# A change to a kernel

A Trainium2 kernel in raw Bass. Each change is traced through the code before it is run; then its result is given, and at the end why.

## The inputs

From the reference program:

~~~python
D_MODEL = 2048
BATCH = 1
SEQ = 256
DEPTH = 1
SSM_GROUP = 16
SSM_WIDTH = D_MODEL // 2
SSM_GROUPS = SSM_WIDTH // SSM_GROUP
SSM_STATE = 64
DT_MIN = 0.001
DT_MAX = 0.1
N_HEADS = 16
QK_NOPE = 128
QK_ROPE = 64
V_HEAD = 128
Q_LORA = 512
KV_LORA = 512
ROPE_THETA = 10000.0
BLOCK_Q = 128
N_BRANCHES = 2
GATE_WIDTH = N_BRANCHES * D_MODEL
IN_WIDTH = SSM_WIDTH + Q_LORA + KV_LORA + QK_ROPE + GATE_WIDTH
D_FF = -(-8 * D_MODEL // (3 * 256)) * 256
DEEPNORM_ALPHA = (2.0 * DEPTH) ** 0.25
DEEPNORM_BETA = (8.0 * DEPTH) ** -0.25
LN_EPS = 1e-5
RMS_EPS = 1e-6
kernel_name = "hybrid_s5_mla_gated_deepnorm"
~~~

The reference program's inputs, by name, type and shape:

~~~text
x: float32 [1, 256, 2048]
positions: int32 [1, 256]
w_in: float32 [1, 2048, 6208]
ssm_lambda_re: float32 [1, 64, 64]
ssm_lambda_im: float32 [1, 64, 64]
ssm_log_dt: float32 [1, 64]
ssm_b_re: float32 [1, 64, 64, 16]
ssm_b_im: float32 [1, 64, 64, 16]
ssm_c_re: float32 [1, 64, 16, 64]
ssm_c_im: float32 [1, 64, 16, 64]
ssm_d: float32 [1, 64, 16]
w_glu: float32 [1, 1024, 4096]
q_norm_g: float32 [1, 512]
w_uq: float32 [1, 512, 3072]
kv_norm_g: float32 [1, 512]
w_ukv: float32 [1, 512, 4096]
w_out: float32 [1, 2048, 2048]
ln1_g: float32 [1, 2048]
ln1_b: float32 [1, 2048]
w_ffn_gate: float32 [1, 2048, 5632]
w_ffn_up: float32 [1, 2048, 5632]
w_ffn_down: float32 [1, 5632, 2048]
ln2_g: float32 [1, 2048]
ln2_b: float32 [1, 2048]
~~~

## The kernel

This version passes the check below. Parts that the changes do not touch are left out, as marked.

~~~python
from contextlib import ExitStack
import numpy as np
import concourse.bass as bass
from concourse import mybir
P = 128
TOK = 256
D = 2048
SSM_W, LORA, ROPE, HEADS = 1024, 512, 64, 16
GROUP, STATE = 16, 64
D_FF = 5632
ALPHA = 2.0 ** 0.25
LN_EPS, RMS_EPS = 1e-5, 1e-6
SM_SCALE = 1.0 / (192.0 ** 0.5)
KT = D // P
FT = D_FF // P
UT = SSM_W // P
CT = LORA // P
SLAB = 8 * P
RING = 4
# ... lines 20 to 22 left out
NC = TOK // STEP
# ... lines 24 to 33 left out
FFN_PER, FFN_TURNS = 8, FT // 2
DOWN0 = FFN0 + FFN_PER * FFN_TURNS
DOWN_PER = 22
# ... lines 37 to 42 left out
C_ID, C_MASK, C_T, C_ONES, C_INVF, C_HALFPI, C_RMSEPS, C_LNEPS = 0, 128, 384, 640, 768, 769, 770, 771
# ... lines 44 to 56 left out
POOL_HEAD = (10, 13, 16, 19)
DVE_HEAD = tuple(k for k in range(HEAD_PER) if k != HEAD_HOLE and k not in POOL_HEAD)
N_DVE, N_POOL = len(DVE_HEAD), len(POOL_HEAD)
LO_HEAD = HEAD0
# ... lines 61 to 67 left out
class Steps:
    def __init__(self, eng, sem):
        self.eng, self.sem, self.base, self.n = eng, sem, 0, 0
    def __call__(self, ins):
        ins.then_inc(self.sem, 1)
        self.n += 1
    def wait(self):
        self.eng.wait_ge(self.sem, self.base + self.n)
# ... lines 76 to 81 left out
def build(nc, slabs, x, pos, consts, cols, ssm, ssm_b, ssm_c, ln_rows, out):
    with ExitStack() as ctx:
        def sem(name):
            return ctx.enter_context(nc.semaphore(name))
        base = 16512
        def at(name, off, shape, dt=F32):
            return nc.alloc_sbuf_tensor_at(name, shape, dt, offset=off)
        o = base
        raw = at("raw", o, [P, RING, SLAB]); o += RING * SLAB * 4
        whi = at("whi", o, [P, RING, SLAB], F32R); o += RING * SLAB * 4
# ... lines 92 to 98 stand in the diff
        start = at("start", o, [P, 8]); o += 32
        a0 = o
        xT = at("xT", a0, [P, KT, 2, TOK], F32R)
        rows = at("rows", a0, [P, 2, D])
        gb = at("gb", a0 + 16384, [P, 2, D])
        a1 = a0 + 32768
        cT = at("cT", a1, [P, 2 * CT, 2, TOK], F32R)
        prod = at("prod", a1 + 16384, [P, 4, PT * NC])
        wpad = at("wpad", a1 + 16384, [P, 2, PT, P])
        cosT = at("cosT", a1 + 24576, [P, PT, NC])
        sinT = at("sinT", a1 + 26624, [P, PT, NC])
        states = at("states", a1 + 28672, [P, 2, PT * NC])
        wtmpC = at("wtmpC", a1 + 24576, [P, 4, (STEP - 1) * PT * GROUP])
        mixT = at("mixT", a1, [P, KT, 2, TOK], F32R)
        hT = at("hT", a1, [P, KT, 2, TOK], F32R)
        a2 = a1 + 32768
        kmat = at("kmat", a2, [P, PT, P])
        tmp = at("tmp", a2, [P, 4, TOK])
        a3 = a2 + 4096
        act = at("act", a3, [P, FT, 2, TOK], F32R)
        o = a3
        mla = at("mla", o, [P, KT, TOK])
        xrow = at("xrow", o, [P, 2, D]); o += 16384
# ... lines 122 to 135 left out
        cP = at("cP", o, [P, PAIRS, 2, GROUP]); o += 4096
        prob = at("prob", o, [P, 384]); o += 1536
        probT = at("probT", o, [P, 384]); o += 1536
        ropecs = at("ropecs", o, [P, 2, TOK]); o += 2048
        sp = at("ssm_small", o, [P, 12, PAIRS]); o += 1536
        power = at("power", o, [P, 2, 5, PAIRS]); o += 1280
        d4 = at("d4", o, [P, 4, UT]); o += 128
# ... lines 143 to 148 stand in the diff
        ang = at("ang", a2 + 1024, [P, 3, TOK])
        squares = at("squares", a1 + 24576, [P, 8, TOK])
        rinv = at("rinv", a2, [P, 2, TOK])
# ... lines 152 to 158 stand in the diff
        hi_ready, lo_dve, lo_pool, slab_used = sem("hi_ready"), sem("lo_dve"), sem("lo_pool"), sem("slab_used")
        half_done, row_free = sem("half_done"), sem("row_free")
        tile_free = [sem(f"tile_free{b}") for b in range(2)]
        rope_read, glu_a_read = sem("rope_read"), sem("glu_a_read")
        in_x = [sem(f"in_x{n}") for n in range(4)]
        in_ident, in_cst, in_ssm, in_small, in_rows, in_gb = sem("in_ident"), sem("in_cst"), sem("in_ssm"), sem("in_small"), sem("in_rows"), sem("in_gb")
        out_stored = sem("out_stored")
        dve_step, act_step = sem("dve_step"), sem("act_step")
        xt_psum, xt_hi, xt_lo = sem("xt_psum"), sem("xt_hi"), sem("xt_lo")
        ssm_exp, ssm_phase, ssm_trig = sem("ssm_exp"), sem("ssm_phase"), sem("ssm_trig")
        rope_phase, rope_trig = sem("rope_phase"), sem("rope_trig")
        sq_ready, ss_psum, rms_root, c_ready, c_hi, c_lo = (sem(n) for n in (
            "sq_ready", "ss_psum", "rms_root", "c_ready", "c_hi", "c_lo"))
        phase_ready, trig_ready, bu_psum, rotated, states_ready = (
            sem(n) for n in ("phase_ready", "trig_ready", "bu_psum", "rotated", "states_ready"))
        pad_zero, u_zero, c_zero, k_zero, in_u, in_d, in_y = (sem(n) for n in (
            "pad_zero", "u_zero", "c_zero", "k_zero", "in_u", "in_d", "in_y"))
        b_base, c_base, b_powers, c_powers, wt_psum, wb_ready, k_psum, k_ready, y_psum, y_ready = (sem(n) for n in (
            "b_base", "c_base", "b_powers", "c_powers", "wt_psum", "wb_ready", "k_psum", "k_ready", "y_psum", "y_ready"))
        qk_ready, scores, max_ready, exp_done, prob_ready, pt_psum, pt_copied = (
            sem(n) for n in ("qk_ready", "scores", "max_ready", "exp_done", "prob_ready",
                             "pt_psum", "pt_copied"))
        o_psum, o_read, v_ready = sem("o_psum"), sem("o_read"), sem("v_ready")
        y_act, y_hi, y_lo = sem("y_act"), sem("y_hi"), sem("y_lo")
        glu_tanh, mix_sum, mix_hi, mix_lo = (sem(n) for n in (
            "glu_tanh", "mix_sum", "mix_hi", "mix_lo"))
        var_ready, root_ready, normed, h_psum, h_dve, h_act, h_hi, h_lo, h_rows = (sem(n) for n in (
# ... lines 186 to 193 stand in the diff
        @block.sync
        def _(sy):
            def load(at_dram, s, done, count):
                sy.wait_ge(done, count)
                sy.dma_start(raw[:, s:s + 1, :], slabs[bass.ds(at_dram, 1)].rearrange("a p n -> p a n")
                             ).then_inc(raw_ready[s], 16)
            def skip(s, done, count):
                sy.wait_ge(done, count)
                sy.sem_inc(raw_ready[s], 16)
# ... lines 203 to 205 left out
            def load_x(n):
                cut = slice(n * 512, (n + 1) * 512)
                sy.dma_start(xrow[:, :, cut], x_v[:, :, cut]).then_inc(in_x[n], 16)
            def first_slab(s):
                sy.dma_start(raw[:, s:s + 1, :], slabs[s:s + 1].rearrange("a p n -> p a n")
                             ).then_inc(raw_ready[s], 16)
            sy.dma_start(cst[:, 0:P], consts[:, 0:P]).then_inc(in_ident, 16)
# ... lines 213 to 218 left out
            sy.dma_start(sp[:, 0:3, :], ssm).then_inc(in_ssm, 16)
            sy.dma_start(cst[:, P:C_N], consts[:, P:C_N]).then_inc(in_cst, 16)
# ... lines 221 to 224 left out
            sy.dma_start(bpar[:], ssm_b).then_inc(in_small, 16)
            load(6, 2, lo_dve, 3)
            sy.dma_start(cP[:], ssm_c).then_inc(in_small, 16)
            sy.dma_start(col[:], cols).then_inc(in_small, 16)
            sy.dma_start(posi[:], pos.to_broadcast([P, TOK])).then_inc(in_small, 16)
            for b in range(STEP):
                for q in range(4):
                    sy.dma_start(d4[32 * b:32 * b + 32, q, :], cols[32 * q:32 * q + 32, P_D:P_D + UT]).then_inc(in_d, 16)
# ... lines 233 to 242 left out
            def shift(b):
                return 1 if b < STEP - 1 else 0
            def pieces(n):
                return [(p // 4, p % 4) for p in range(3 * n, 3 * n + 3 if n < 4 else 16)]
            def spread_u(n):
                if n == 0:
                    sy.wait_ge(u_zero, 2)
                    for e in range(2):
                        sy.wait_ge(tile_free[e], FREE0[e])
# ... lines 252 to 255 left out
            def gather_y(m0, m1, n):
                if n == 0:
                    sy.wait_ge(bu_psum, HG)
                    sy.wait_ge(y_ready, m1 + 1)
                for b, q in pieces(n):
                    j = (b + 1) % STEP
                    sy.dma_start(yb[32 * q:32 * q + 32, m0:m1, j, :],
                                 u4[32 * b:32 * b + 32, 4 * m0 + q:4 * m1:4, shift(b):shift(b) + NC]).then_inc(in_y, 16)
            def head_loads(i, spread=False, gather=False):
                for k in range(HEAD_PER):
                    before = k - RING - (RING if k - RING == HEAD_HOLE else 0)
                    if before < 0:
                        done, count = lo_dve, i * N_DVE + (LO_HEAD + before + 1)
                    elif before in POOL_HEAD:
                        done, count = lo_pool, i * N_POOL + (POOL_HEAD.index(before) + 1)
                    else:
                        done, count = lo_dve, i * N_DVE + (LO_HEAD + DVE_HEAD.index(before) + 1)
# ... lines 273 to 284 left out
            def rows_in(i):
                sy.wait_ge(slab_used, GLU0)
# ... lines 287 to 294 left out
            with sy.Fori(2, 4) as i:
# ... lines 296 to 298 left out
            with sy.Fori(0, 4) as i:
                for k in range(4):
                    load(i * 4 + (D_GLU0 + 16) + k, k, *late(i * 4 + (GLU0 + 16) + k))
                sy.dma_start(gb[:, :, bass.ds(i * 512, 512)],
                             ln_rows[0:1, :, bass.ds(i * 512, 512)].to_broadcast([P, 2, 512])).then_inc(in_gb, 16)
            with sy.Fori(0, 8) as i:
# ... lines 305 to 310 left out
            with sy.Fori(1, FFN_TURNS) as i:
                for k in range(FFN_PER):
                    load(i * FFN_PER + (D_FFN0 + k), k % RING, *late(i * FFN_PER + (FFN0 + k)))
            sy.wait_ge(h_rows, 16)
            sy.dma_start(gb[:], ln_rows[1:2].rearrange("a b n -> a (b n)").to_broadcast([P, 2 * D])
                         .rearrange("p (b n) -> p b n", b=2)).then_inc(in_gb, 16)
            with sy.Fori(0, DOWN_PER) as i:
                for k in range(4):
                    load(i * 4 + D_DOWN0 + k, k, *late(i * 4 + (DOWN0 + k)))
# ... lines 320 to 336 stand in the diff
                               ).then_inc(done, 1 + empty_after)
        @block.gpsimd
        def _(po):
            for c in (0, NC):
                nc.gpsimd.memset(u4[:, :, c:c + 1], 0.0).then_inc(u_zero, 1)
            nc.gpsimd.memset(ca[:], 0.0).then_inc(c_zero, 1)
            nc.gpsimd.memset(wpad[:], 0.0).then_inc(pad_zero, 1)
            for i in range(HG):
                if i:
                    po.wait_ge(y_psum, i)
# ... lines 347 to 359 stand in the diff
            def high(i, start, per, k, hole=(), empty=0):
                if k % per in hole:
                    return
                s = (start + k) % RING
                v = i * per + (start + k)
                if isinstance(i, int) and i == 0 and start + k < RING:
                    ac.wait_ge(raw_ready[s], 16)
                else:
                    ac.wait_ge(raw_ready[s], i * (16 * per // RING) + 16 * ((start + k) // RING + 1))
                    ac.wait_ge(slab_used, v - (RING - 1))
                while (k + 1 + empty) % per in hole:
                    empty += 1
                nc.scalar.activation(whi[:, s, :], raw[:, s, :], ACT.Copy).then_inc(hi_ready, 1 + empty)
            for k in range(8):
                ac.wait_ge(xt_psum, k + 1)
                nc.scalar.activation(xT[:, 2 * k:2 * k + 2, 0, :],
                                     ps[:, 2 + k % 6, :].rearrange("p (a t) -> p a t", a=2), ACT.Copy).then_inc(xt_hi, 1)
                if k == 3:
                    high(0, 0, FRONT_PER, 0)
            for k in (1, 2, 3):
                high(0, 0, FRONT_PER, k)
# ... lines 381 to 383 left out
            def front_copy(i, e, slot):
                ac.wait_ge(slab_used, i * 4 + 2 * e + 2)
                nc.scalar.activation(zT[:, bass.ds(slot, 1), :], ps[:, e:e + 1, 0:TOK], ACT.Copy).then_inc(tile_free[e], 1)
            def u_copy(m):
                e = (m + 1) % 2
                ac.wait_ge(slab_used, 2 * m + 20)
                nc.scalar.activation(ustage[:, m, :, :].rearrange("p j k -> p k j"),
                                     ps[:, e, 0:TOK].rearrange("p (k j) -> p k j", j=STEP), ACT.Copy).then_inc(tile_free[e], 1)
# ... lines 392 to 398 left out
            nc.scalar.activation(sp[:, 5, :], theta[:, 0:PAIRS], ACT.Sin, scale=TWO_PI).then_inc(ssm_trig, 1)
            st(nc.scalar.activation(sp[:, 6, :], theta[:, 0:PAIRS], ACT.Abs))
            st.wait()
            nc.scalar.activation(sp[:, 6, :], sp[:, 6, :], ACT.Sin, scale=-TWO_PI,
                                 bias=cst[:, C_HALFPI:C_HALFPI + 1]).then_inc(ssm_trig, 1)
# ... lines 404 to 414 left out
            nc.scalar.activation(ropecs[:, 0, :], ropecs[:, 0, :], ACT.Sin, scale=-1.0,
                                 bias=cst[:, C_HALFPI:C_HALFPI + 1]).then_inc(rope_trig, 1)
# ... lines 417 to 428 left out
            for n in range(2):
                ac.wait_ge(ss_psum, n + 1)
                nc.scalar.activation(rinv[:, n, :], ps[:, SC + n, 0:TOK], ACT.Sqrt, scale=1.0 / LORA,
                                     bias=cst[:, C_RMSEPS:C_RMSEPS + 1]).then_inc(rms_root, 1)
# ... lines 433 to 435 left out
            for m in range(8):
                ac.wait_ge(c_ready, m + 1)
                nc.scalar.activation(cT[:, m, 0, :], zT[:, m, :], ACT.Copy).then_inc(c_hi, 1)
# ... lines 439 to 451 left out
            def trig(n, part):
                if part == 0:
                    ac.wait_ge(phase_ready, n + 1)
                    nc.scalar.activation(sinT[:], cosT[:], ACT.Sin, scale=TWO_PI).then_inc(trig_ready, 1)
# ... lines 456 to 459 left out
                nc.scalar.activation(cosT[:], cosT[:], ACT.Sin, scale=-TWO_PI,
                                     bias=cst[:, C_HALFPI:C_HALFPI + 1]).then_inc(trig_ready, 1)
# ... lines 462 to 464 left out
            def y_high(m):
                ac.wait_ge(y_act, 1 if m < UT - 2 else 2)
                ac.wait_ge(y_psum, HG)
                nc.scalar.activation(yT[:, m, 0, :].rearrange("p (k j) -> p j k", j=STEP), yb[:, m], ACT.Copy).then_inc(y_hi, 1)
            def head_turn(i, last=False):
                def hp(k):
                    high(i, HEAD0, HEAD_PER, k, (HEAD_HOLE,))
                def latent(k, to, h):
                    if h % 2 == 0:
                        ac.wait_ge(half_done, i * 6 + (k + h // 2 + 1))
                    else:
                        ac.wait_ge(slab_used, i * HEAD_PER + (HEAD0 + k + h // 2 + 1))
                    nc.scalar.activation(to[:, h, :], ps[:, h % 2, 0:TOK], ACT.Copy).then_inc(tile_free[h % 2], 1)
# ... lines 478 to 492 left out
                def base():
                    ac.wait_ge(pad_zero, i + 1)
                    for g in range(2):
                        half = slice(64 * g, 64 * g + 64)
# ... lines 497 to 499 left out
                    for g in range(2):
                        half = slice(64 * g, 64 * g + 64)
# ... lines 502 to 519 left out
                def values_out():
                    for t in range(2):
                        if t == 0:
                            ac.wait_ge(half_done, i * 6 + 6)
                        else:
                            ac.wait_ge(slab_used, i * HEAD_PER + HEAD0 + 8)
                        nc.scalar.activation(vT[:, t, :], ps[:, TP + t, :], ACT.Copy).then_inc(v_ready, 1)
# ... lines 527 to 571 left out
            def gate_tanh(i, e):
                ac.wait_ge(slab_used, i * GLU_PER + (GLU0 + 2 * e + 2))
                nc.scalar.activation(tmpB[:, e, :], ps[:, 2 * e + 1, 0:TOK], ACT.Tanh, scale=0.5).then_inc(glu_tanh, 1)
            def mix_high(kt, e):
                ac.wait_ge(mix_sum, kt + 1)
                nc.scalar.activation(mixT[:, bass.ds(kt, 1), 0, :], tmpB[:, 4 + e:5 + e, :], ACT.Copy, scale=0.5).then_inc(mix_hi, 1)
# ... lines 578 to 591 left out
            def norm_root(t, count):
                ac.wait_ge(var_ready, count)
                nc.scalar.activation(rstd[:, t:t + 1], moments[:, t, 1:2], ACT.Sqrt, bias=cst[:, C_LNEPS:C_LNEPS + 1]
                                     ).then_inc(root_ready, 1)
# ... lines 596 to 607 left out
            def scale(k):
# ... lines 609 to 611 left out
                nc.scalar.activation(tmp[:, k % 4, :], ps[:, 2 + (k // 2) % 6, (k % 2) * TOK:(k % 2 + 1) * TOK], ACT.Identity,
                                     bias=col[:, P_B1 + k:P_B1 + k + 1], scale=col[:, P_G1 + k:P_G1 + k + 1]
                                     ).then_inc(h_act, 1)
            for k in range(KT):
                if k % 4 < 2:
                    scale(k + 2)
# ... lines 618 to 620 left out
                nc.scalar.activation(hT[:, k, 0, :], tmp[:, k % 4, :], ACT.Copy).then_inc(h_hi, 1)
                if k in (11, 13):
                    high(0, FFN0, FFN_PER, RING + (k - 11) // 2)
            def ffn_turn(i, first):
                for e in range(2):
                    if not (first and e == 0):
                        high(i, FFN0, FFN_PER, 4 * e + RING)
                        high(i, FFN0, FFN_PER, 4 * e + 1 + RING)
                    ac.wait_ge(row_free, i * 4 + 11 + 2 * e)
                    nc.scalar.activation(tmp[:, 1, :], tmp[:, 0, :], ACT.Silu).then_inc(ffn_silu, 1)
                    high(i, FFN0, FFN_PER, 4 * e + 2 + RING)
                    high(i, FFN0, FFN_PER, 4 * e + 3 + RING)
                    ac.wait_ge(ffn_prod, i * 2 + e + 1)
                    nc.scalar.activation(act[:, bass.ds(i * 2 + e, 1), 0, :], tmp[:, 3:4, :], ACT.Copy).then_inc(act_hi, 1)
# ... lines 635 to 650 stand in the diff
            def head_low(i, k):
                if k in POOL_HEAD:
                    pe.wait_ge(lo_pool, i * N_POOL + (POOL_HEAD.index(k) + 1))
                else:
                    pe.wait_ge(lo_dve, i * N_DVE + (LO_HEAD + DVE_HEAD.index(k) + 1))
            def late_low(v):
                pe.wait_ge(lo_dve, v + (LO_GLU - GLU0 + 1))
            def row_bank(m):
                pe.wait_ge(row_free, m + 1)
            def fold_tile(bank, s, b, src, kts, first, last):
                for n, kt in enumerate(kts):
                    hi = whi[:, s, (b + n) * P:(b + n + 1) * P]
                    lo = wlo[:, s, (b + n) * P:(b + n + 1) * P]
                    mm(ps[:, bank, 0:TOK], hi, src[:, kt, 0, :], start=(first and n == 0), stop=False)
                    mm(ps[:, bank, 0:TOK], hi, src[:, kt, 1, :], start=False, stop=False)
                    ins = mm(ps[:, bank, 0:TOK], lo, src[:, kt, 0, :], start=False,
                             stop=(last and n == len(kts) - 1))
                return ins
            def feature_tile(bank, s, b, src, kts, first, last):
                for n, kt in enumerate(kts):
                    hi = whi[:, s, (b + n) * P:(b + n + 1) * P]
                    lo = wlo[:, s, (b + n) * P:(b + n + 1) * P]
                    mm(ps[:, bank, :], hi, src[:, kt].rearrange("p a t -> p (a t)"),
                       start=(first and n == 0), stop=False)
# ... lines 675 to 687 stand in the diff
                pe.wait_ge(in_x[k // 2], 16)
                if k >= 6:
                    pe.wait_ge(xt_lo, k - 5)
                for a in range(2):
                    for t in range(2):
                        kt = 2 * k + a
                        ins = nc.tensor.transpose(ps[:, 2 + k % 6, a * TOK + t * P:a * TOK + (t + 1) * P],
                                                  xrow[:, t, kt * P:(kt + 1) * P], ident)
                ins.then_inc(xt_psum, 1)
            def front_half(i, e, h, empty_after=0):
                pe.wait_ge(lo_dve, i * 4 + (2 * e + h + 1))
                fold_tile(e, 2 * e + h, 0, xT, range(8 * h, 8 * h + 8), h == 0, h == 1
                          ).then_inc(slab_used, 1 + empty_after)
# ... lines 701 to 725 left out
            with pe.Fori(0, HG) as i:
# ... lines 727 to 729 left out
                def latent_tiles(k, n0, n_tiles, src0, extra=0):
                    head_low(i, k)
                    for b in range(n_tiles):
                        evicted(b % 2, n0 + b // 2)
                        ins = fold_tile(b % 2, k % RING, CT * b, cT, range(src0, src0 + CT), True, True)
                        if b < n_tiles - 1:
                            ins.then_inc(half_done, 1)
                    ins.then_inc(slab_used, 1 + extra)
# ... lines 738 to 766 left out
                def y_product():
                    pe.wait_ge(k_ready, i * 10 + 10)
                    pe.wait_ge(states_ready, i * 2 + 2)
                    for n in range(PT):
                        o_ = ps[:, YP, n * NC:(n + 1) * NC]
# ... lines 772 to 776 left out
                def score(h):
# ... lines 778 to 783 left out
                    for q, (c0, n) in enumerate(((0, P), (P, 2 * P))):
                        o_ = ps[:, SC, c0:c0 + n]
# ... lines 786 to 788 left out
                def turn_probs(h):
# ... lines 790 to 794 left out
                    nc.tensor.transpose(ps[:, TP, 2 * P:3 * P], prob[:, 2 * P:3 * P], ident).then_inc(pt_psum, 1)
# ... lines 796 to 803 left out
                def gate_half(n):
# ... lines 805 to 811 left out
                    ins.then_inc(slab_used, 1)
# ... lines 813 to 821 left out
                for h in range(2):
                    head_low(i, 6 + h)
                    for t in range(2):
                        ins = row_tile(TP + t, (6 + h) % RING, t, cT, range(CT + 2 * h, CT + 2 * h + 2), h == 0, h == 1)
                        if h == 1 and t == 0:
                            ins.then_inc(half_done, 1)
                    ins.then_inc(slab_used, 1)
# ... lines 829 to 841 left out
            for half in (0, 1):
                for e in range(2):
# ... lines 844 to 849 left out
                    if half == 1:
                        ins.then_inc(slab_used, 1)
            def glu_tile(i, e):
                late_low(i * GLU_PER + (GLU0 + e))
                fold_tile(e, e, 0, yT, range(UT), True, True).then_inc(slab_used, 1)
# ... lines 855 to 861 left out
            def panel(src, src_ready, n_slabs, slot0, v, low, m):
                def part(k, t):
                    if t == 0:
                        pe.wait_ge(src_ready, 2 * k + 2)
                        low(v + k)
                    if k == 0:
                        row_bank(m + t)
                    ins = row_tile(t, (slot0 + k) % RING, t, src, (2 * k, 2 * k + 1), k == 0, k == n_slabs - 1)
                    if t == 0 and k == n_slabs - 1:
                        ins.then_inc(half_done, 1)
                    if t == 1:
                        ins.then_inc(slab_used, 1)
                for k in range(n_slabs - RING):
                    part(k, 0)
                    part(k, 1)
                for t in range(2):
                    for k in range(n_slabs - RING, n_slabs):
                        part(k, t)
# ... lines 880 to 897 left out
            for k in range(KT):
                h, n = k // 8, k % 8
                if k == 0:
                    for e in range(2):
                        row_bank(8 + e)
                pe.wait_ge(h_lo, k + 1)
                for e in range(2):
                    if n == 0:
                        late_low(FFN0 + 2 * h + e)
                    ins = feature_tile(e, 2 * h + e, n, hT, (k,), k == 0, k == KT - 1)
                    if n == 7:
                        ins.then_inc(slab_used, 1)
            def ffn_tiles(i, e0):
                for e in range(e0, 4):
                    row_bank(i * 4 + (8 + e))
                    for h in range(2):
                        k = 2 * e + h
                        late_low(i * FFN_PER + (FFN0 + k))
                        feature_tile(e % 2, k % RING, 0, hT, range(8 * h, 8 * h + 8), h == 0, h == 1
                                     ).then_inc(slab_used, 1)
# ... lines 918 to 927 stand in the diff
            V = nc.vector
            def front_low(v):
                low_part(ve, V, v, v % RING, lo_dve, FRONT_HOLES if v == HEAD0 - FRONT_HOLES - 1 else 0)
            for k in range(8):
                ve.wait_ge(xt_hi, k + 1)
                V.tensor_tensor(xT[:, 2 * k:2 * k + 2, 1, :], ps[:, 2 + k % 6, :].rearrange("p (a t) -> p a t", a=2),
                                xT[:, 2 * k:2 * k + 2, 0, :].bitcast(F32), ALU.subtract).then_inc(xt_lo, 1)
# ... lines 935 to 940 left out
            def s5_angle():
# ... lines 942 to 945 left out
                st(V.tensor_scalar(w[1], w[0], MAGIC, None, ALU.add)); st.wait()
                st(V.tensor_scalar(w[1], w[1], MAGIC, None, ALU.subtract)); st.wait()
                V.tensor_tensor(theta[:, 0:PAIRS], w[0], w[1], ALU.subtract).then_inc(ssm_phase, 1)
                st(V.tensor_tensor(w[2], re, re, ALU.mult))
                st(V.tensor_tensor(w[3], im, im, ALU.mult)); st.wait()
                st(V.tensor_tensor(w[2], w[2], w[3], ALU.add)); st.wait()
# ... lines 952 to 967 left out
            def s5_powers():
# ... lines 969 to 988 left out
                st(V.tensor_scalar(t[0], theta[:], MAGIC, None, ALU.add)); st.wait()
                st(V.tensor_scalar(t[0], t[0], MAGIC, None, ALU.subtract)); st.wait()
# ... lines 991 to 1006 left out
            def rope_angle():
                st(V.tensor_copy(ang[:, 0, :], posi[:])); st.wait()
                st(V.tensor_scalar(ang[:, 0, :], ang[:, 0, :], cst[:, C_INVF:C_INVF + 1], None, ALU.mult)); st.wait()
                st(V.tensor_scalar(ang[:, 1, :], ang[:, 0, :], INV_2PI, MAGIC, ALU.mult, ALU.add)); st.wait()
                st(V.tensor_scalar(ang[:, 1, :], ang[:, 1, :], MAGIC, None, ALU.subtract)); st.wait()
                for part in (PI_A, PI_B, PI_C):
                    st(V.scalar_tensor_tensor(ang[:, 0, :], ang[:, 1, :], -part, ang[:, 0, :], ALU.mult, ALU.add)); st.wait()
# ... lines 1014 to 1022 left out
            ve.wait_ge(slab_used, 18)
# ... lines 1024 to 1061 left out
            with ve.Fori(0, HG) as i:
# ... lines 1063 to 1076 left out
                def sums(to, from_, ops, signal):
                    st.wait()
                    for g in range(2):
                        half = slice(64 * g, 64 * g + 64)
# ... lines 1081 to 1119 left out
                def recur(n0, n1):
                    if n0 == 0:
                        st.wait()
                    for n in range(n0, n1):
                        a_ = sp[:, 3, bass.ds(i * PT + n, 1)].to_broadcast([P, NC])
                        part = slice(n * NC, (n + 1) * NC)
# ... lines 1126 to 1137 left out
                def y_out():
                    ve.wait_ge(y_psum, i + 1)
                    parts = ((slice(0, P - 32), 1), (slice(P - 32, P), 0))
# ... lines 1141 to 1181 left out
                def head_out(h):
# ... lines 1183 to 1185 left out
                    V.scalar_tensor_tensor(g_, g_, 1.0, ps[:, OP, 0:TOK], ALU.add, ALU.mult).then_inc(o_read, 1)
# ... lines 1187 to 1231 left out
            for m in range(UT):
                ve.wait_ge(y_hi, m + 1)
                V.tensor_tensor(yT[:, m, 1, :].rearrange("p (k j) -> p j k", j=STEP), yb[:, m],
                                yT[:, m, 0, :].rearrange("p (k j) -> p j k", j=STEP).bitcast(F32), ALU.subtract).then_inc(y_lo, 1)
            def mix(kt, e):
# ... lines 1237 to 1240 left out
                st(V.scalar_tensor_tensor(tmpB[:, 3:4, :], gate[:, bass.ds(kt, 1), :], 1.0, tmpB[:, 2:3, :],
                                          ALU.add, ALU.mult)); st.wait()
                V.scalar_tensor_tensor(tmpB[:, 4 + e:5 + e, :], tmpB[:, 3:4, :], 0.5, mla[:, bass.ds(kt, 1), :],
                                       ALU.mult, ALU.add).then_inc(mix_sum, 1)
# ... lines 1245 to 1249 left out
            def late_low(v, s):
                low_part(ve, V, v, s, lo_dve)
            def glu_turn(i, first):
# ... lines 1253 to 1257 left out
                if not first:
# ... lines 1259 to 1267 left out
            with ve.Fori(1, 8) as i:
# ... lines 1269 to 1272 left out
            late_low(OUT0 + 2, 2)
            mix_low(KT - 1, 1)
            late_low(OUT0 + 3, 3)
            def residual(n, t, m, half, v_last):
                if t == 0:
                    ve.wait_ge(half_done, half + 1)
                else:
                    ve.wait_ge(slab_used, v_last + 1)
                r_ = rows[:, t, bass.ds(n * 512, 512)]
# ... lines 1282 to 1290 stand in the diff
            ve.wait_ge(in_rows, 64)
            def out_low(i, k):
                late_low(i * OUT_PER + (OUT0 + RING + k), k % RING)
            def out_residual(i, t):
                residual(i, t, i * 2, i + 6 * HG, i * OUT_PER + OUT0 + OUT_PER - 1)
            with ve.Fori(0, 3) as i:
                st.enter(i, DVE_OUT_STEPS)
# ... lines 1298 to 1308 left out
            def normalise_rows(t):
                for c in range(4):
                    r_ = rows[:, t, c * 512:(c + 1) * 512]
                    V.tensor_scalar(r_, r_, moments[:, t, 0:1], rstd[:, t:t + 1], ALU.subtract, ALU.mult
# ... lines 1313 to 1319 left out
            def scale(k):
# ... lines 1321 to 1326 left out
            def h_low(k):
                ve.wait_ge(h_hi, k + 1)
                V.tensor_tensor(hT[:, k, 1, :], tmp[:, k % 4, :], hT[:, k, 0, :].bitcast(F32), ALU.subtract).then_inc(h_lo, 1)
# ... lines 1330 to 1339 left out
            def ffn_turn(i, first):
                def tile_sum(out_, bank, v):
                    ve.wait_ge(slab_used, v + 1)
                    V.tensor_reduce(out_, ps[:, bank, :].rearrange("p (a t) -> p t a", a=2), mybir.AxisListType.X, ALU.add
                                    ).then_inc(row_free, 1)
                for e in range(2):
# ... lines 1346 to 1357 left out
                    ve.wait_ge(row_free, i * 4 + (12 + 2 * e))
# ... lines 1359 to 1361 left out
                    V.tensor_tensor(act[:, bass.ds(n, 1), 1, :], tmp[:, 3:4, :],
                                    act[:, bass.ds(n, 1), 0, :].bitcast(F32), ALU.subtract).then_inc(act_lo, 1)
                    ve.wait_ge(act_lo, n + 1)
            def h_row(c):
                cut = bass.ds(c * 256, 256)
                r_ = rows[:, :, cut]
                V.tensor_tensor(r_, r_, gb[:, 0:1, cut].to_broadcast([P, 2, 256]), ALU.mult).then_inc(h_rows, 1)
                ve.wait_ge(h_rows, c * 2 + 1)
                V.tensor_tensor(r_, r_, gb[:, 1:2, cut].to_broadcast([P, 2, 256]), ALU.add).then_inc(h_rows, 1)
            ffn_turn(0, True)
            ve.wait_ge(in_gb, 64)
            ve.wait_ge(h_psum, 8)
            with ve.Fori(1, 9) as i:
                h_row(i - 1)
                ffn_turn(i, False)
            with ve.Fori(9, FFN_TURNS) as i:
                ffn_turn(i, False)
            ve.wait_ge(h_rows, 16)
            def down_low(n, k):
# ... lines 1381 to 1408 stand in the diff
    if k >= SLAB:
        return t.reshape(m // P, P, k // SLAB, SLAB).transpose(0, 2, 1, 3).reshape(-1, P, SLAB)
    n = SLAB // k
    return t.reshape(m // P // n, n, P, k).transpose(0, 2, 1, 3).reshape(-1, P, SLAB)
def blocks_for_rows(w):
    return w.reshape(-1, 2, P, 512).transpose(0, 2, 1, 3).reshape(-1, P, SLAB)
def pack_slabs(w_in, w_uq, w_ukv, w_glu, w_out, w_gate, w_up, w_down):
# ... lines 1416 to 1418 left out
    o_gm = o_gs + D
    half = ROPE // 2
    k_rope = w_in[:, o_kr:o_gs]
    parts = [blocks_for_features(np.concatenate([w_in[:, o_q:o_kr], k_rope, k_rope, w_in[:, :SSM_W]], axis=1))]
    uq = w_uq.reshape(LORA, HEADS, P + ROPE)
    ukv = w_ukv.reshape(LORA, HEADS, 2 * P)
    for g in range(HG):
        hs = slice(4 * g, 4 * g + 4)
        parts.append(blocks_for_features(uq[:, hs, :P].reshape(LORA, 512)))
        parts.append(blocks_for_features(ukv[:, hs, :P].reshape(LORA, 512)))
        parts.append(blocks_for_features(np.concatenate([uq[:, hs, P:P + half].reshape(LORA, P),
                                                         uq[:, hs, P + half:].reshape(LORA, P)], axis=1)))
        parts.append(blocks_for_rows(ukv[:, hs, P:].reshape(LORA, 512)))
        parts.append(blocks_for_features(w_in[:, o_gm + 512 * g:o_gm + 512 * (g + 1)]))
        parts.append(blocks_for_features(w_in[:, o_gs + 512 * g:o_gs + 512 * (g + 1)]))
# ... lines 1434 to 1442 left out
    return np.concatenate(parts, axis=0)
# ... lines 1444 to 1487 left out
~~~

## The check

Each version is built for the chip and then run in the instruction-level simulator with its race detector on. The run must end, and the outputs must be finite and agree with the reference within bounds. A version can fail by a data race, a semaphore race, a deadlock, NaN or inf, wrong values, a read of memory that it has not written, or a refusal by the build. The simulator fills memory that was never written with NaN and refuses most reads of bytes that still belong to an earlier tile.

## Change 1, to the kernel above

~~~diff
--- before.py
+++ after.py
@@ -92,7 +92,7 @@
         wlo = at("wlo", o, [P, RING, SLAB], F32R); o += RING * SLAB * 4
         cst = at("cst", o, [P, C_N]); o += 3104
         col = at("col", o, [P, P_N]); o += 192
-        stats = at("stats", o, [P, 2, 4, 6]); o += 192
+        stats = at("stats", o, [P, 2, 5, 6]); o += 256
         moments = at("moments", o, [P, 2, 2]); o += 32
         rstd = at("rstd", o, [P, 2]); o += 32
         sm = at("sm", o, [P, 8]); o += 32
@@ -143,6 +143,10 @@
         vT = at("vT", o, [P, 2, 4 * P]); o += 4096
         qr = at("qr", o, [P, 2, TOK]); o += 2048
         assert o <= a3 + FT * 2 * TOK * 4 and a3 + FT * 2 * TOK * 4 + 4 * PAIRS <= nc.sbuf_usable_end
+        lnrow = at("lnrow", a1, [P, D], F32R)
+        scol, scol_r = at("scol", a2, [P, 2, P]), at("scol_r", a2, [P, 2, P], F32R)
+        srow = at("srow", a2 + 1024, [P, 2, P], F32R)
+        rdiag = at("rdiag", a2 + 2048, [P, 2, P])
         bpar = at("bpar", a1, [P, 2, PAIRS, GROUP])
         bprod = at("bprod", a1 + 4096, [P, 4, PAIRS * GROUP])
         posi = at("posi", a2, [P, TOK], I32)
@@ -152,7 +156,6 @@
         theta = at("theta", a3 + FT * 2 * TOK * 4, [P, PAIRS])
         ps = ctx.enter_context(nc.psum_tensor("ps", [P, 8, 512], F32))
         GEMM, BU, YP, SC, TP, OP = 0, 2, 4, 5, 6, 7
-        OUT_CUT = ((0, 512, 1024), (0, 768, 1536))
         ident = cst[:, C_ID:C_ID + P]
         tvals = cst[:, C_T:C_T + TOK]
         raw_ready = [sem(f"raw_ready{s}") for s in range(RING)]
@@ -186,8 +189,8 @@
             "var_ready", "root_ready", "normed", "h_psum", "h_dve", "h_act", "h_hi", "h_lo", "h_rows"))
         ffn_silu, ffn_prod, act_hi, act_lo, out_ready = (sem(n) for n in (
             "ffn_silu", "ffn_prod", "act_hi", "act_lo", "out_ready"))
-        shift_ready, out_normed, out_scaled, out_ready_pool = (sem(n) for n in (
-            "shift_ready", "out_normed", "out_scaled", "out_ready_pool"))
+        lnrow_hi, lnrow_lo, split_done, s_ready, s_psum, s_copied, diag_ready, x_psum, out_act = (sem(n) for n in (
+            "lnrow_hi", "lnrow_lo", "split_done", "s_ready", "s_psum", "s_copied", "diag_ready", "x_psum", "out_act"))
         def blocks(a):
             return a[:].rearrange("p c n (b g x) -> p c n b g x", b=STEP, g=2)
         block = ctx.enter_context(nc.Block())
@@ -320,17 +323,21 @@
             out_v = out.rearrange("(t p) d -> p t d", p=P)
             def store(t, c0, c1):
                 sy.dma_start(out_v[:, t, c0:c1], rows[:, t, c0:c1]).then_inc(out_stored, 16)
-            for t, (c0, c1, c2) in enumerate(OUT_CUT):
-                sy.wait_ge(out_ready, 2 * t + 1)
-                store(t, c0, c1)
-                if t == 0:
-                    sy.wait_ge(out_ready, 2)
-                    store(0, c1, c2)
-                sy.wait_ge(out_ready_pool, t + 1)
-                store(t, c2, D)
-            sy.wait_ge(out_ready, 4)
-            store(1, c1, c2)
-            sy.wait_ge(out_stored, 6 * 16)
+            sy.wait_ge(out_ready, 1)
+            store(0, 0, 512)
+            for n in (1, 2):
+                sy.wait_ge(out_act, n)
+                store(0, n * 512, n * 512 + 512)
+            sy.wait_ge(out_ready, 2)
+            store(0, 1536, D)
+            for n in (1, 2):
+                sy.wait_ge(out_ready, 2 + n)
+                store(1, n * 512, n * 512 + 512)
+            sy.wait_ge(out_act, 3)
+            store(1, 0, 512)
+            sy.wait_ge(out_ready, 5)
+            store(1, 1536, D)
+            sy.wait_ge(out_stored, 8 * 16)
         def low_part(eng, unit, v, s, done, empty_after=0):
             eng.wait_ge(hi_ready, v + 1)
             unit.tensor_tensor(wlo[:, s, :], raw[:, s, :], whi[:, s, :].bitcast(F32), ALU.subtract
@@ -347,13 +354,6 @@
                     nc.gpsimd.memset(wpad[:], 0.0).then_inc(pad_zero, 1)
                 for k in POOL_HEAD:
                     low_part(po, nc.gpsimd, i * HEAD_PER + HEAD0 + k, k % RING, lo_pool)
-            po.wait_ge(in_gb, 80)
-            for t in range(2):
-                c2 = OUT_CUT[t][2]
-                po.wait_ge(out_normed, t + 1)
-                nc.gpsimd.tensor_tensor(rows[:, t, c2:], rows[:, t, c2:], gb[:, 0, c2:], ALU.mult).then_inc(out_scaled, 1)
-                po.wait_ge(out_scaled, t + 1)
-                nc.gpsimd.tensor_tensor(rows[:, t, c2:], rows[:, t, c2:], gb[:, 1, c2:], ALU.add).then_inc(out_ready_pool, 1)
         @block.scalar
         def _(ac):
             st = Steps(ac, act_step)
@@ -635,16 +635,29 @@
             ffn_turn(0, True)
             with ac.Fori(1, FFN_TURNS) as i:
                 ffn_turn(i, False)
-            with ac.Fori(0, DOWN_PER - 1) as i:
+            ac.wait_ge(in_gb, 80)
+            for k in range(4):
+                high(0, DOWN0, 4, k + RING)
+                half, cut = slice(64 * (k // 2), 64 * (k // 2) + 64), slice(1024 * (k % 2), 1024 * (k % 2) + 1024)
+                ac.wait_ge(slab_used, DOWN0)
+                nc.scalar.activation(lnrow[half, cut], gb[half, k // 2, cut], ACT.Copy).then_inc(lnrow_hi, 1)
+            with ac.Fori(1, DOWN_PER - 1) as i:
                 for k in range(4):
                     high(i, DOWN0, 4, k + RING)
             first_root()
-            for t in range(2):
-                norm_root(t, 3 + t)
-                ac.wait_ge(shift_ready, t + 1)
-                c2 = OUT_CUT[t][2]
-                nc.scalar.activation(rows[:, t, c2:], rows[:, t, c2:], ACT.Identity, bias=sm[:, t:t + 1],
-                                     scale=rstd[:, t:t + 1]).then_inc(out_normed, 1)
+            def s_copy(t, bank):
+                ac.wait_ge(s_psum, t + 1)
+                nc.scalar.activation(srow[:, t, :], ps[:, bank, 0:P], ACT.Copy).then_inc(s_copied, 1)
+            def out_copy(t, n, bank, count):
+                ac.wait_ge(x_psum, count)
+                nc.scalar.activation(rows[:, t, n * 512:n * 512 + 512], ps[:, bank, :], ACT.Copy).then_inc(out_act, 1)
+            norm_root(0, 3)
+            s_copy(0, 7)
+            norm_root(1, 4)
+            out_copy(0, 1, 2, 1)
+            out_copy(0, 2, 3, 2)
+            s_copy(1, 0)
+            out_copy(1, 0, 4, 6)
         @block.tensor
         def _(pe):
             mm = nc.tensor.matmul
@@ -675,13 +688,14 @@
                     done = last and n == len(kts) - 1
                     ins = mm(ps[:, bank, TOK:512], lo, src[:, kt, 0, :], start=False, stop=done)
                 return ins
-            def row_tile(bank, s, t, src, kts, first, last):
+            def row_tile(bank, s, t, src, kts, first, last, c0=0, c1=512):
                 for n, kt in enumerate(kts):
-                    hi, lo = whi[:, s, n * 512:(n + 1) * 512], wlo[:, s, n * 512:(n + 1) * 512]
+                    hi, lo = whi[:, s, n * 512 + c0:n * 512 + c1], wlo[:, s, n * 512 + c0:n * 512 + c1]
                     xh, xl = src[:, kt, 0, t * P:(t + 1) * P], src[:, kt, 1, t * P:(t + 1) * P]
-                    mm(ps[:, bank, :], xh, hi, start=(first and n == 0), stop=False)
-                    mm(ps[:, bank, :], xh, lo, start=False, stop=False)
-                    ins = mm(ps[:, bank, :], xl, hi, start=False, stop=(last and n == len(kts) - 1))
+                    o_ = ps[:, bank, 0:c1 - c0]
+                    mm(o_, xh, hi, start=(first and n == 0), stop=False)
+                    mm(o_, xh, lo, start=False, stop=False)
+                    ins = mm(o_, xl, hi, start=False, stop=(last and n == len(kts) - 1))
                 return ins
             pe.wait_ge(in_ident, 16)
             for k in range(8):
@@ -918,10 +932,57 @@
             ffn_tiles(0, 2)
             with pe.Fori(1, FFN_TURNS) as i:
                 ffn_tiles(i, 0)
-            with pe.Fori(0, 2) as i:
+            with pe.Fori(0, 1) as i:
                 for p in range(2):
                     panel(act, act_lo, DOWN_PER, DOWN_PER * p, i * (2 * DOWN_PER) + DOWN0 + DOWN_PER * p, late_low,
                           i * 4 + (8 + 2 * FT + 2 * p))
+            panel(act, act_lo, DOWN_PER, 2 * DOWN_PER, DOWN0 + 2 * DOWN_PER, late_low, 8 + 2 * FT + 4)
+            v, m = DOWN0 + 3 * DOWN_PER, 8 + 2 * FT + 6
+            def last_part(k, t):
+                def part(bank, c0, c1):
+                    return row_tile(bank, (v + k) % RING, t, act, (2 * k, 2 * k + 1), k == 0, k == DOWN_PER - 1, c0, c1)
+                if t == 0:
+                    part(0, 0, 512)
+                else:
+                    part(1, 0, 256)
+                    part(6, 256, 512).then_inc(slab_used, 1)
+            for k in range(DOWN_PER - RING):
+                late_low(v + k)
+                for t in range(2):
+                    if k == 0:
+                        row_bank(m + t)
+                    last_part(k, t)
+            for k in range(DOWN_PER - RING, DOWN_PER):
+                late_low(v + k)
+                ins = row_tile(0, (v + k) % RING, 0, act, (2 * k, 2 * k + 1), False, k == DOWN_PER - 1)
+            ins.then_inc(half_done, 1)
+            for k in range(DOWN_PER - RING, DOWN_PER):
+                ins = row_tile(1, (v + k) % RING, 1, act, (2 * k, 2 * k + 1), False, k == DOWN_PER - 1, 0, 256)
+            ins.then_inc(split_done, 1)
+            def turn_shift(t, bank):
+                pe.wait_ge(s_ready, t + 1)
+                nc.tensor.transpose(ps[:, bank, 0:P], scol[:, t, :], ident).then_inc(s_psum, 1)
+            for k in range(DOWN_PER - RING, DOWN_PER):
+                row_tile(6, (v + k) % RING, 1, act, (2 * k, 2 * k + 1), False, k == DOWN_PER - 1, 256, 512).then_inc(slab_used, 1)
+                if k == DOWN_PER - 2:
+                    turn_shift(0, 7)
+            def offset(t, n, bank, scaled):
+                pe.wait_ge(s_copied, t + 1)
+                cut = slice(n * 512, n * 512 + 512)
+                ins = mm(ps[:, bank, :], srow[:, t, :], lnrow[:, cut], start=True, stop=not scaled)
+                if scaled:
+                    pe.wait_ge(diag_ready, t + 1)
+                    ins = mm(ps[:, bank, :], rdiag[:, t, :], rows[:, t, cut], start=False, stop=True)
+                ins.then_inc(x_psum, 1)
+            pe.wait_ge(lnrow_lo, 4)
+            offset(0, 1, 2, True)
+            offset(0, 2, 3, True)
+            pe.wait_ge(row_free, 2 + 8 + 2 * FT + 7)
+            turn_shift(1, 0)
+            offset(1, 1, 5, False)
+            offset(1, 2, 7, False)
+            offset(1, 3, 0, False)
+            offset(1, 0, 4, True)
         @block.vector
         def _(ve):
             st = Steps(ve, dve_step)
@@ -1282,9 +1343,9 @@
                 V.scalar_tensor_tensor(r_, r_, ALPHA, ps[:, t, :], ALU.mult, ALU.add).then_inc(row_free, 1)
                 ve.wait_ge(row_free, m + (t + 3))
                 st(V.bn_stats(stats[:, t, bass.ds(n, 1), :].rearrange("p a b -> p (a b)"), r_))
-            def statistics(t):
+            def statistics(t, parts=4):
                 st.wait()
-                V.bn_aggr(moments[:, t, :], stats[:, t, :, :].rearrange("p a b -> p (a b)")).then_inc(var_ready, 1)
+                V.bn_aggr(moments[:, t, :], stats[:, t, 0:parts, :].rearrange("p a b -> p (a b)")).then_inc(var_ready, 1)
             def inverse_root(t, count):
                 ve.wait_ge(root_ready, count)
                 st(V.reciprocal(rstd[:, t:t + 1], rstd[:, t:t + 1])); st.wait()
@@ -1381,28 +1442,72 @@
                 late_low(DOWN0 + n * DOWN_PER + k, (n * DOWN_PER + k) % RING)
             def down_residual(n, t):
                 residual(n, t, n * 2 + (8 + 2 * FT), n + 6 * HG + 4, n * DOWN_PER + DOWN0 + DOWN_PER - 1)
+            def times_gain(n, t):
+                st.wait()
+                r_ = rows[:, t, n * 512:n * 512 + 512]
+                st(V.tensor_tensor(r_, r_, gb[:, 0, n * 512:n * 512 + 512], ALU.mult))
+            def lnrow_low(k):
+                half, cut = slice(64 * (k // 2) + 32, 64 * (k // 2) + 64), slice(1024 * (k % 2), 1024 * (k % 2) + 1024)
+                ve.wait_ge(lnrow_hi, k + 1)
+                V.tensor_tensor(lnrow[half, cut], gb[half, k // 2, cut], lnrow[half, cut].bitcast(F32), ALU.subtract
+                                ).then_inc(lnrow_lo, 1)
             for n in range(4):
                 for k in range(RING, DOWN_PER):
                     down_low(n, k)
+                    if n == 0 and k in (10, 12, 14, 16):
+                        lnrow_low(k // 2 - 5)
+                    if n == 0 and k == 18:
+                        st(V.memset(scol[:], 0.0)); st.wait()
+                        st(V.memset(scol[:, :, 64:P:32], 1.0))
                 if n < 3:
                     down_residual(n, 0)
                     down_low(n + 1, 0)
                     down_low(n + 1, 1)
+                    if n > 0:
+                        times_gain(n, 0)
                     down_residual(n, 1)
                     down_low(n + 1, 2)
                     down_low(n + 1, 3)
-            for t in range(2):
-                down_residual(3, t)
-                statistics(t)
-                inverse_root(t, 3 + t)
-                if t == 0:
-                    ve.wait_ge(in_gb, 80)
-                V.scalar_tensor_tensor(sm[:, t:t + 1], moments[:, t, 0:1], -1.0, rstd[:, t:t + 1], ALU.mult, ALU.mult
-                                       ).then_inc(shift_ready, 1)
-                for c0, c1 in zip(OUT_CUT[t], OUT_CUT[t][1:]):
-                    r_ = rows[:, t, c0:c1]
-                    st(V.scalar_tensor_tensor(r_, r_, moments[:, t, 0:1], gb[:, 0, c0:c1], ALU.subtract, ALU.mult)); st.wait()
-                    V.scalar_tensor_tensor(r_, r_, rstd[:, t:t + 1], gb[:, 1, c0:c1], ALU.mult, ALU.add).then_inc(out_ready, 1)
+                    times_gain(n, 1)
+            def shift(t):
+                st(V.scalar_tensor_tensor(sm[:, t:t + 1], moments[:, t, 0:1], -1.0, rstd[:, t:t + 1], ALU.mult, ALU.mult)); st.wait()
+                st(V.tensor_copy(scol_r[:, t, 0:64:32], sm[:, t:t + 1].to_broadcast([P, 2]))); st.wait()
+                V.tensor_tensor(scol_r[:, t, 1:2], sm[:, t:t + 1], scol[:, t, 0:1], ALU.subtract).then_inc(s_ready, 1)
+                V.tensor_scalar(rdiag[:, t, :], ident, rstd[:, t:t + 1], None, ALU.mult).then_inc(diag_ready, 1)
+            def centred(t, n):
+                r_ = rows[:, t, n * 512:n * 512 + 512]
+                st(V.scalar_tensor_tensor(r_, r_, moments[:, t, 0:1], gb[:, 0, n * 512:n * 512 + 512], ALU.subtract, ALU.mult))
+            def scaled(t, n):
+                st.wait()
+                r_ = rows[:, t, n * 512:n * 512 + 512]
+                V.scalar_tensor_tensor(r_, r_, rstd[:, t:t + 1], gb[:, 1, n * 512:n * 512 + 512], ALU.mult, ALU.add).then_inc(out_ready, 1)
+            def half_residual(e):
+                if e == 0:
+                    ve.wait_ge(split_done, 1)
+                else:
+                    ve.wait_ge(slab_used, DOWN0 + 4 * DOWN_PER)
+                r_ = rows[:, 1, 1536 + 256 * e:1792 + 256 * e]
+                st(V.scalar_tensor_tensor(r_, r_, ALPHA, ps[:, (1, 6)[e], 0:TOK], ALU.mult, ALU.add)); st.wait()
+                st(V.bn_stats(stats[:, 1, 3 + e, :], r_))
+            down_residual(3, 0)
+            statistics(0)
+            inverse_root(0, 3)
+            shift(0)
+            centred(0, 0)
+            scaled(0, 0)
+            half_residual(0)
+            half_residual(1)
+            statistics(1, 5)
+            centred(0, 3)
+            inverse_root(1, 4)
+            shift(1)
+            scaled(0, 3)
+            times_gain(3, 1)
+            st.wait()
+            for n, bank, count in ((1, 5, 3), (2, 7, 4), (3, 0, 5)):
+                r_ = rows[:, 1, n * 512:n * 512 + 512]
+                ve.wait_ge(x_psum, count)
+                V.scalar_tensor_tensor(r_, r_, rstd[:, 1:2], ps[:, bank, :], ALU.mult, ALU.add).then_inc(out_ready, 1)
 def blocks_for_features(w):
     k, m = w.shape
     t = w.reshape(k // P, P, m // P, P).transpose(2, 1, 0, 3).reshape(m // P, P, k)
~~~

### Trace

1. The diff, in order.
- `stats` grows to five slots (+64 bytes).
- New names: `lnrow` at a1; `scol`/`scol_r` at a2; `srow` at a2+1024; `rdiag` at a2+2048.
- `OUT_CUT` and four semaphores go; nine semaphores come.
- sync stores in eight 512-column pieces.
- gpsimd's tail is removed.
- ACT peels trip 0 of the down loop, fills `lnrow`, and gets a new tail.
- PE: `row_tile` gains `c0, c1`; the last panel splits over banks 0, 1 and 6; transposes use banks 7 and 0; offset products use banks 2, 3, 5, 7, 0, 4.
- DVE: `times_gain`, `lnrow_low`, the `scol` memsets and a new tail.

2. Space. 16512 + 3×16384 = 65664. `cst` 68768, `col` 68960, `stats` 69216, `moments` 69248, `rstd` 69280, `sm` 69312, `start` 69344 = a0. a1 = 102112, a2 = 134880, a3 = 138976. `act` is 44×2×256×4 = 90112, ending at 229088. PAIRS is 32 (1536 = 12×PAIRS×4), so `theta` ends at 229216. The Trainium skill gives 224 KiB = 229376 per partition, which leaves 160 bytes. `nc.sbuf_usable_end` itself is not printed. The new names lie inside the old `hT` and `tmp` bytes: 8192 at a1, and 3072 at a2 out of 4096.

3. `lnrow`. Is `hT` still being read when ACT writes? `ac.wait_ge(slab_used, DOWN0)` covers every FFN slab, so it is free. `ac.wait_ge(in_gb, 80)` covers the second gain/bias load. k=0,1 fill partitions 0–63 with gain; k=2,3 fill 64–127 with bias. `lnrow_low` rewrites 32–63 and 96–127 with the remainders after `lnrow_hi` k+1. Its inputs both start at partition 32, or both at 96, the same quadrant. All 128×2048 values are written before `pe.wait_ge(lnrow_lo, 4)`.

4. Does the peel stall? Trip 0 converts slabs DOWN0+4..7, interleaved with the four copies; `Fori(1, 21)` runs slabs +8..+87. DVE's `lnrow_low(0)` sits after `down_low` k=10, whose `hi_ready` already follows all four copies. The `gb` load is issued by sync before its down loads and needs only `h_rows` 16 from the FFN phase. No cycle arises.

5. Removed waits. DVE lost `ve.wait_ge(in_gb, 80)`. Its first use of new `gb` is `lnrow_low(0)`, behind `lnrow_hi`, which ACT raises only after `in_gb` 80. `times_gain` and `centred` come later on DVE, so the order carries over.

6. `scol`. Who writes it before the transpose? Both memsets at n=0, k=18, with a `st.wait()` between them: zeros, then ones at columns 64 and 96. The bytes were `tmp[:,0]`, last read by ACT's Silu; `lnrow_low` has already waited on later ACT work by then. `shift(t)` writes columns 0 and 32 through `scol_r` (rounded), waits, then column 1 = sm − `scol[:,t,0]`. The two names share address and size, and the wait precedes the read. `s_ready` follows column 1.

Transposed rows are 0: s_hi, 1: s_lo, 32: s_hi, 64 and 96: 1. Against `lnrow` this sums to s·gain + bias, without only s_lo·gain_lo. All other rows are zeros against finite values. The arithmetic holds.

7. Last panel counts. Before the down phase `row_free` is 2+8+88 = 98; `residual` with m = 96+2n waits for 99 at n=0, t=0, which agrees. The last panel has m = 102, so `row_bank` waits for 103 and 104, after `residual(2, 0)` and `(2, 1)`. `pe.wait_ge(row_free, 2 + 8 + 2 * FT + 7)` is 105, reached by `residual(3, 0)`; bank 0 is then free for the transpose. `slab_used`: 18 from `last_part`, 4 from the bank 6 loop, total DOWN0+88, matching `half_residual(1)`. ACT's last slab, +87, needs DOWN0+84 = 66+18, raised before PE waits for the last low parts.

Slots: DOWN0 is a multiple of 4, as load and `high` must agree, so `(v + k) % RING` equals DVE's `(n * DOWN_PER + k) % RING`.

8. Banks. Bank 6 was last read in the `scale` copies; PE waited for `h_lo` of all 16 tiles since, so it is free. `half_residual(0)` reads bank 1 after `split_done`, while PE is on bank 6. Bank 7 takes the t=0 transpose; `offset` waits `s_copied` 1 before PE goes on, and `offset(1,2,7)` comes later still. Bank 0 takes the t=1 transpose, ACT copies it, and `offset(1,1,5)` has waited `s_copied` 2 before `offset(1,3,0)`. Each accumulation group has its own bank and begins with `start=True`, so the bank-wide clearing the Trainium skill describes under PSUM touches no other open group. Bank 1 and bank 6 groups each start at k=0 and stop at k=21.

9. Possible cycle at the tail. PE stops at `turn_shift(0, 7)` before the last bank 6 slab, wanting DVE's `shift(0)`. That needs `half_done` (already raised) and ACT's `norm_root(0, 3)`, which needs only `var_ready` 3. So PE proceeds. DVE then waits `split_done`, final `slab_used`, and `root_ready` 4; ACT reaches `norm_root(1, 4)` after `s_copy(0, 7)`, fed by the transpose just released. `shift(1)` releases `turn_shift(1, 0)`. The chain ends.

10. `rows` and values. Row tile 0: pieces 1 and 2 get gain in `times_gain`, after `bn_stats` by `st.wait()`. PE reads them after `diag_ready`, a DVE signal behind several waits. The product diag(rstd)·rows adds r·gain·rstd to the offset. ACT overwrites only after `x_psum` 1 and 2. Pieces 0 and 3 use `centred` and `scaled`. Row tile 1: gains for n=0,1,2 are in the `n < 3` branch, n=3 in the tail. `x_psum` order is (0,1), (0,2), (1,1), (1,2), (1,3), (1,0); DVE's 3, 4, 5 with banks 5, 7, 0 and ACT's 6 with bank 4 match.

11. Statistics. Tile 1 has three parts of 512 and two of 256, five slots in `stats[:, 1, 0:5]`. This is right if `bn_aggr` weights by the counts in each six-value record; the Trainium skill does not say. A six-value record per part leaves room for counts, but the point stays open.

12. Stores. `out_ready` runs 1: (0,0), 2: (0,3), 3–5: tile 1 pieces 1–3. `out_act` runs 1, 2: tile 0 pieces 1 and 2, then 3: tile 1 piece 0. Sync's waits match these and the final 8×16.

13. Weighing. No certain fault was met. Left over are the 160-byte margin and the unequal part sizes. The riskiest new access is the bank 0 transpose after the residual read, closed by `row_free` 105; next is the `scol` reread, closed by `st.wait()`. The forecast is a pass.

Verdict before the run: it passes the check (chance of passing: 79 in 100).

### Result

The version read memory that it had not written, or went out of bounds.

~~~text
RuntimeError: Attempt to read data for sbuf tensor scol_100 (id: 57) accessed memory that's potentially conflicting with
  - scol_r_101 (line 88, 
~~~

## Trying a fix

The message, cut after `scol_r_101 (line 88,`, says that a read of `scol` (id 57) met bytes held under `scol_r`. Both come from two `at` calls at `a2`. The memsets write through `scol`; `shift(t)` then writes columns 0 and 32 through `scol_r`. Its next line reads `scol[:, t, 0:1]`, column 0, under the other name, and `turn_shift` would read the whole row as `scol`. The `st.wait()` orders the write but does not change which allocation owns the bytes; the change's double allocation set this off. A repair can use one allocation with the F32R rounding kept on both writes. Casting the two outputs from `scol` does this. `lnrow`, `srow` and `rdiag` are each written and read under one name.

~~~diff
--- before.py
+++ after.py
@@ -145,5 +145,5 @@
         assert o <= a3 + FT * 2 * TOK * 4 and a3 + FT * 2 * TOK * 4 + 4 * PAIRS <= nc.sbuf_usable_end
         lnrow = at("lnrow", a1, [P, D], F32R)
-        scol, scol_r = at("scol", a2, [P, 2, P]), at("scol_r", a2, [P, 2, P], F32R)
+        scol = at("scol", a2, [P, 2, P])
         srow = at("srow", a2 + 1024, [P, 2, P], F32R)
         rdiag = at("rdiag", a2 + 2048, [P, 2, P])
@@ -1472,6 +1472,6 @@
             def shift(t):
                 st(V.scalar_tensor_tensor(sm[:, t:t + 1], moments[:, t, 0:1], -1.0, rstd[:, t:t + 1], ALU.mult, ALU.mult)); st.wait()
-                st(V.tensor_copy(scol_r[:, t, 0:64:32], sm[:, t:t + 1].to_broadcast([P, 2]))); st.wait()
-                V.tensor_tensor(scol_r[:, t, 1:2], sm[:, t:t + 1], scol[:, t, 0:1], ALU.subtract).then_inc(s_ready, 1)
+                st(V.tensor_copy(scol[:, t, 0:64:32].bitcast(F32R), sm[:, t:t + 1].to_broadcast([P, 2]))); st.wait()
+                V.tensor_tensor(scol[:, t, 1:2].bitcast(F32R), sm[:, t:t + 1], scol[:, t, 0:1], ALU.subtract).then_inc(s_ready, 1)
                 V.tensor_scalar(rdiag[:, t, :], ident, rstd[:, t:t + 1], None, ALU.mult).then_inc(diag_ready, 1)
             def centred(t, n):
~~~

Every write and read of the split column now names `scol`, so neither the subtraction nor the transpose meets a foreign owner. Bytes, counts and waits stay as they were, and both outputs keep F32R rounding. The new risk is a bitcast on an output, since the printed casts are on inputs and go from F32R to F32. Beyond it, the unequal parts in `bn_aggr` and the untried tail products could hide a second fault. A pass is likelier. Chance of passing: 82 in 100.

The patched version passed the check.

The pass confirms that naming `scol` alone, with `.bitcast(F32R)` on both outputs, satisfies the ownership rule, and that the build takes an output cast. The patch only quiets the check: addresses, values and waits are as before, and no overlap or part of the change is given up. It was not run on a chip. Neither cast was tested alone, and the pass does not show which read raised the message.

## Why change 1 failed

The rule that decides is the check's own: most reads of bytes that belong to another tensor are refused, whatever waits stand between, and the one in the message was. Before the change, values needed in both dtypes, such as `hT` and `act`, lived in one F32R tensor read through `.bitcast(F32)`.

By the code a chip would read the right data either way: one address and shape, `st.wait()` before the subtraction, `s_ready` before the transpose.

The trace in hindsight. Step 6 went wrong. It saw the pair and closed it with "The two names share address and size, and the wait precedes the read." That answers a race, not the check's other rule on bytes of an earlier tile. It took equal address and size to make two allocations one tensor for the checker, though the printed `hT` and `act` show the other way, a cast view of one tensor.

Step 13 repeated the error by naming `st.wait()` as what closes the `scol` reread. Step 11 left the five unequal `bn_aggr` parts open; the patched version keeps them, and they passed in the simulator. The recounted space (229216 of 229376) and `row_free` values (98, 99, 103 to 105) stand. The run showed no second fault.

To carry over. When a change gives two names overlapping bytes, for two dtypes or for any other reason, follow each read back to the name that last wrote those bytes; a semaphore wait does not satisfy the simulator's ownership check, whereas a bitcast view of one tensor did here.
